# A change to a kernel

A Trainium2 kernel in raw Bass. Each change is traced through the code before it is run; then its result is given, and at the end why.

## The inputs

From the reference program:

~~~python
D_MODEL = 1024
BATCH = 1
SEQ = 256
DEPTH = 2
CONV_CH = D_MODEL // 4
CONV_WIDTH = 31
MOBA_HEADS = 4
MOBA_HEAD_DIM = D_MODEL // 16
MOBA_WIDTH = MOBA_HEADS * MOBA_HEAD_DIM
MOBA_BLOCK = 256
MOBA_TOPK = 3
MOBA_Q_CHUNK = 64
GLA_HEADS = 4
GLA_WIDTH = D_MODEL // 2
GLA_DV = GLA_WIDTH // GLA_HEADS
GLA_DK = GLA_DV // 2
GLA_GATE_RANK = 16
GLA_TAU = 16.0
GLA_CHUNK = 32
MIX_WIDTH = CONV_CH + MOBA_WIDTH + GLA_WIDTH
D_FF = 2816
FFN_CONV_WIDTH = 3
NORM_EPS = 1e-6
NEG_INF = -1e30
COL_A = 2 * CONV_CH
COL_B = 3 * MOBA_WIDTH
COL_C_Q = GLA_HEADS * GLA_DK
COL_C_K = GLA_HEADS * GLA_DK
COL_C_V = GLA_WIDTH
COL_C_G = GLA_GATE_RANK
COL_C_R = GLA_WIDTH
COL_C = COL_C_Q + COL_C_K + COL_C_V + COL_C_G + COL_C_R
IN_COLS = COL_A + COL_B + COL_C
CTX_LEN = 256
GRID_W = 64
HEAD_DIM = 64
N_HEADS = D_MODEL // HEAD_DIM
NA_HEADS = N_HEADS // 2
WA_HEADS = N_HEADS - NA_HEADS
WA_KV_HEADS = max(1, WA_HEADS // 4)
NA_KH = 8
NA_KW = 16
WA_WINDOW = 128
WA_BLOCK = 128
N_MOD = 9
def setup_inputs(seed=0):
    out = dict(first_inputs(seed))
    for name, value in second_inputs(seed + 1).items():
        if name != "x":
            out[name + "_2"] = value
    return out
def setup_inputs(seed=0):
    import zlib
    import numpy as np
    out = dict(_drawn_inputs(seed))
    spreads = {}
    factors = {'conv_b': 2.856,
     'conv_ln_b': 5.712,
     'ffn_conv_b': 2.914,
     'b_ada_2': 2.778,
     'norm_g_2': 8.0,
     'qk_norm_g_2': 8.0,
     'na_rpb_2': 8.0,
     'wa_sink_2': 8.0}
    for name, (base, spread) in spreads.items():
        noise = np.random.default_rng([zlib.crc32(name.encode()), seed]).standard_normal(out[name].shape)
        drawn = base * np.exp(spread * noise) if base else spread * noise
        out[name] = __import__('jax').numpy.asarray(drawn.astype(out[name].dtype))
    for name, factor in factors.items():
        out[name] = (out[name] * factor).astype(out[name].dtype)
    return out
~~~

## The kernel

This version passes the check below. Parts that the changes do not touch are left out, as marked.

~~~python
from contextlib import ExitStack
import numpy as np
import concourse.bass as bass
from concourse import mybir
F32 = mybir.dt.float32
F32R = mybir.dt.float32r
BF16 = mybir.dt.bfloat16
I32 = mybir.dt.int32
ALU = mybir.AluOpType
ACT = mybir.ActivationFunctionType
AX = mybir.AxisListType
P = 128
D = 1024
KT = D // P
SEQ = 256
CTX = 256
DEPTH = 2
# ... lines 18 to 24 left out
UNIT = 1024
RAW = 6
HIGH = 4
AHEAD = 3
LAG = 2
ADA_RING = 2
GROUPS = ((0, 6), (6, 11))
# ... lines 32 to 34 left out
EPS = 1e-6
# ... lines 36 to 72 left out
    def __init__(self, kind, n_units, u, l=0, blk=0, m0=0, pairs=0, ffn=0):
        self.kind, self.n_units, self.u = kind, n_units, u
        self.l, self.blk, self.m0, self.pairs, self.ffn = l, blk, m0, pairs, ffn
def make_plan():
    blocks = []
    total = dict(u=0)
    def add(kind, units, **kw):
        blocks.append(Block(kind, units, total["u"], **kw))
# ... lines 81 to 97 left out
def first_unit(kind, l, blk=0):
    return next(b.u for b in PLAN if b.kind == kind and b.l == l and b.blk == blk)
def up_unit(l, blk, ffn, m, q):
    b = next(b for b in PLAN if b.kind == "up" and (b.l, b.blk, b.ffn) == (l, blk, ffn) and b.m0 <= m < b.m0 + b.pairs)
    return b.u + 4 * (m - b.m0) + q
def down_unit(l, blk, ffn, half, j):
    b = next(b for b in PLAN if b.kind == "down" and (b.l, b.blk, b.ffn) == (l, blk, ffn)
             and b.m0 <= j < b.m0 + b.pairs)
    return b.u + half * b.pairs + j - b.m0
QB_ORDER = np.concatenate([np.arange(64) + 64 * h for t in range(4) for h in (t, t + 4)])
class Stage:
    def __init__(self, s, kind, steps, count, solo, ring, fresh, l=0, blk=0, which=0, ffn=0, old=None, kv_only=False,
                 late=False, proj=None):
        self.s, self.kind, self.steps = s, kind, steps
        self.solo, self.ring, self.fresh = solo, ring, fresh
# ... lines 113 to 118 stand in the diff
            self.early = 2 * l
        self.tok = count["tok"]
        self.v = count["v"]
        self.upd = count["upd"]
        self.sq = count["sq"]
        self.rs = count["rs"]
        self.sc = count["sc"]
        self.hr = count["hr"]
        self.pair = count["pair"]
        self.grp = count["grp"]
        self.qk = count["qk"]
        self.nm = count["nm"]
class Old:
    def __init__(self, s, ring, tok, gate):
        self.s, self.ring, self.tok, self.gate = s, ring, tok, gate
G = None
MIX1_UNITS = [0, 2, 1, 3, 10, 11, 12, G, 13, 14, 15, 16, 17, 18, G, 4, 5, G, 6, 7, 8, G, 9, G, 19, G, 20, G, 21, G, 22]
OUT_UNITS = [0, 2, 4, 6, 1, 3, 5, 7]
# ... lines 137 to 142 stand in the diff
COPY_FIRST = (4, 10, 16, 18, 23)
def make_streams():
    count = {s: dict(tok=0, v=0, upd=0, sq=0, rs=0, sc=0, hr=0, pair=0, grp=0, qk=0, nm=0) for s in "AB"}
    stages = dict(A=[], B=[])
    mode = dict(A=None, B=None)
    def add(s, kind, steps, solo, more, **kw):
        c = count[s]
        mixing = kind == "mix1" or (kind == "norm" and kw["blk"] == 1 and kw["which"] == 0)
        ring = 4 if solo and not mixing else 2
        st = Stage(s, kind, steps, c, solo, ring, mode[s] is not None and mode[s] != ring, **kw)
        mode[s] = ring
        stages[s].append(st)
        c["v"] += sum(u is not None for u in steps)
        for name, n in more.items():
            c[name] += n
        return st
    def norm(s, solo, blk, which, l, old):
        add(s, "norm", [G, G, G, G], solo, dict(tok=1, upd=1 if old else 0, sq=3, rs=1, sc=8, hr=8, nm=1), l=l,
            blk=blk, which=which, old=old)
    def ffn(s, solo, l, blk, which):
# ... lines 163 to 168 left out
        add(s, "ffn", steps, solo, dict(tok=PAIRS + 2 * len(GROUPS), pair=PAIRS), l=l, blk=blk, ffn=which)
        return Old(s, 4 if solo else 2, tok, None if blk == 1 else (l, 2 * which))
# ... lines 171 to 179 left out
    def in2(s, l, solo, kv_only, late=False):
# ... lines 181 to 189 left out
        return add(s, "in2", steps, solo, dict(tok=5 if kv_only else 9 - late, qk=n, rs=n), l=l, kv_only=kv_only,
                   late=late)
    def att2(s, l, solo, proj):
        add(s, "att2", [G] * (19 if solo else 3 * 18), solo, dict(tok=16 + proj.late, grp=16), l=l, proj=proj)
    def out2(s, l, solo):
        o = first_unit("out", l, 2)
        add(s, "out2", [o + u for u in OUT_UNITS], solo, dict(tok=2), l=l)
        return Old(s, 4 if solo else 2, count[s]["tok"] - 1, (l, 1))
    old = None
    for l in range(DEPTH):
        norm("A", True, 1, 0, l, old)
        norm("A", True, 1, 1, l, mix1(l))
        old = ffn("A", True, l, 1, 0)
    add("A", "final", [G, G, G], True, dict(tok=1, upd=1, sq=3, rs=1, nm=1), blk=1, old=old)
    for s in "AB":
        old = None
        for l in range(DEPTH):
            last = l == DEPTH - 1
            if s == "B" and last:
                norm(s, False, 2, 0, l, old)
                old = ffn(s, False, l, 2, 0)
                norm(s, False, 2, 1, l, old)
                in2(s, l, False, True)
                continue
            norm(s, False, 2, 0, l, old)
            old = ffn(s, False, l, 2, 0)
            norm(s, False, 2, 1, l, old)
            att2(s, l, last, in2(s, l, False, False, last))
            old = out2(s, l, last)
            norm(s, last, 2, 2, l, old)
            old = ffn(s, last, l, 2, 1)
        if s == "A":
            add("A", "end", [G], True, dict(upd=1), old=old)
    return stages, count
STAGES, COUNT = make_streams()
class Visit:
# ... lines 226 to 231 stand in the diff
        if visits[i].stage.kind == "norm" and visits[i].stage.early is not None:
# ... lines 233 to 238 stand in the diff
    return out
def make_order():
    todo = {s: weave([Visit(s, st, i, u) for st in STAGES[s] for i, u in enumerate(st.steps)]) for s in "AB"}
    joint = next(i for i, v in enumerate(todo["A"]) if not v.stage.solo)
    shared = {v.unit for v in todo["B"] if v.unit is not None}
    order = todo["A"][:joint]
# ... lines 245 to 252 stand in the diff
            return False
        if b[ib].stage.kind == "in2" and not b[ib].stage.kv_only and b[ib].i in A_FIRST and ia < len(a) \
                and not (a[ia].stage.kind == "att2" and a[ia].i > A_FIRST[b[ib].i]):
            return False
        u = b[ib].unit
        if u is None:
            return True
        if u not in open_units:
            return False
        ahead = len(open_units) - open_units.index(u) - 1
        return ahead >= LAG or ia >= len(a) or a[ia].unit is None or a[ia].unit not in shared
    def a_may():
        return ia < len(a) and (a[ia].unit is None or len(open_units) <= (LAG if a[ia].unit in shared else 0)) \
            and not (a[ia].stage.solo and ib < len(b)) \
            and not (a[ia].stage.kind == "in2" and a[ia].i in B_FIRST and b[ib].stage.kind == "in2"
                     and not b[ib].stage.kv_only and b[ib].i < B_FIRST[a[ia].i]) \
            and not (a[ia].stage.kind == "att2" and a[ia].i == 0 and ib < len(b) and b[ib].stage.kind == "in2"
                     and not (b[ib].i >= FIRST_KV and (len(b[ib].stage.steps) - b[ib].i) % 3 == 0))
    while ia < len(a) or ib < len(b):
        moved = False
        if a_may():
            if a[ia].unit in shared:
                open_units.append(a[ia].unit)
            order.append(a[ia])
            ia += 1
            moved = True
        if b_may():
            if b[ib].unit is not None:
                open_units.remove(b[ib].unit)
            order.append(b[ib])
            ib += 1
            moved = True
        assert moved, (ia, ib)
    units = []
    at = {}
    for v in order:
        if v.unit is None:
            continue
        if v.unit not in at:
            at[v.unit] = len(units)
            units.append(v.unit)
        v.g = at[v.unit]
        v.final = v.s == "B" or v.unit not in shared
    assert sorted(units) == list(range(TOTAL["u"]))
    return order, units
ORDER, UNITS = make_order()
FIRST_STEPS = len(STAGES["A"][0].steps)
def place_ada():
    t = 0
    for v in ORDER:
        st = v.stage
        if v.unit is None or not v.final or t >= ADA_UNITS:
            continue
        left = len(st.steps) - v.i
        if st.kind == "mix1":
            v.ada = int(left in (3, 4))
        elif st.kind == "ffn" and st.blk == 1:
            n, roomy = (v.i - 24, (1, 3, 5, 6, 7, 9, 11)) if v.i < 36 else (v.i - 56, (1, 3, 5))
            v.ada = int(n in roomy)
        elif st.kind == "ffn" and st.blk == 2:
            v.ada = int(left > 4)
        t += v.ada
        if st.kind == "ffn" and st.blk == 1 and st.l == DEPTH - 1 and left == 1:
# ... lines 316 to 321 stand in the diff
    for v in ORDER:
        if v.unit is not None:
            n[v.s] += 1
            if v.final:
                out[v.g] = (v.s, n[v.s])
    return out
FREED = visits_until()
class Group:
    def __init__(self, i, tok, q, keys, v, scale=1.0, causal=None, bias=None, window=None, sink=None, si=0, yi=0,
                 out=None, dst=None):
        self.i, self.tok, self.q, self.keys, self.v, self.scale = i, tok, q, keys, v, scale
        self.causal, self.bias, self.window = causal, bias, window
        self.sink, self.si, self.yi, self.out, self.dst = sink, si, yi, out, dst
        self.nk = SEQ * len(keys)
class Counter:
# ... lines 337 to 345 left out
class Semaphores:
    def __init__(self, new):
# ... lines 348 to 364 left out
        self.w_hi = new("w_hi")
        self.w_lo = new("w_lo")
        self.raw_in = [new(f"raw_in{i}") for i in range(RAW)]
# ... lines 368 to 397 left out
class StreamSemaphores:
    def __init__(self, new, s):
# ... lines 400 to 408 left out
        self.rstd = new("rstd" + s)
# ... lines 410 to 434 left out
    def __init__(self, name, half):
        self.name, self.half = name, half
FIRST_JOINT = next(i for i, st in enumerate(STAGES["A"]) if not st.solo)
KV_FIRST = [st.tok + 5 for st in STAGES["B"] if st.kind == "in2"]
KV_READY = [st.tok + (5 if st.kv_only else 8) for st in STAGES["B"] if st.kind == "in2"]
def build_kernel(nc, xT, ctxT, wstream, adastream, par, const, imask, cond, outT):
    with ExitStack() as ctx:
        K = 1024
        whole = (nc.sbuf_base + 31) // 32 * 32
        base = (whole + 127) // 128 * 128
        SPACE = 207 * K
        ctx.enter_context(nc.sbuf_tensor("whole", [P, SPACE // 4], F32))
        def at(name, off, shape, dt=F32, limit=SPACE):
            size = int(np.prod(shape[1:])) * (2 if dt == BF16 else 4)
# ... lines 449 to 456 stand in the diff
        small = [186 * K + 256]
        def sb(name, shape, dt=F32):
            t = at(name, small[0], shape, dt)
            small[0] += (4 * int(np.prod(shape[1:])) + 31) // 32 * 32
            return t
        PAR = sb("PAR", [P, N_PAR])
        CON = sb("CON", [P, N_CONST])
        MASKI = sb("MASKI", [P, P], I32)
        MOD = sb("MOD", [P, DEPTH, MODS, 2])
        GAIN = sb("GAIN", [P, DEPTH, 3, KT, 2])
        GATE = sb("GATE", [P, DEPTH, 3, KT, 2])
        EXPO = sb("EXPO", [P, 16])
        NS = sb("NS", [P, DEPTH, 8])
        S = Semaphores(lambda name: ctx.enter_context(nc.semaphore(name)))
        A, B = Stream("A", 0), Stream("B", 1)
        streams = dict(A=A, B=B)
        AA, AB = 72 * K + 192, 124 * K + 192
        for s, h_at, x_at, arena in ((A, 40 * K + 192, 150 * K + 256, AA), (B, 56 * K + 192, 158 * K + 256, AB)):
# ... lines 475 to 496 left out
        A.SQ = [at("SQA0", AA + 30 * K, [P, 4, SEQ]), at("SQA1", AA + 34 * K, [P, 4, SEQ])]
        B.SQ = [at("SQB0", AB + 20 * K, [P, 4, SEQ]), at("SQB1", AB, [P, 4, SEQ])]
        A.SG = at("SGA", AA + 28 * K, [P, 2 * SEQ])
        B.SG = at("SGB", AB + 24 * K, [P, 2 * SEQ])
        H0_hi, H0_lo = B.H_hi, B.H_lo
        ROOT = at("ROOT", AB, [P, SEQ])
        U = at("U", AA + 24 * K, [P, 4, SEQ])
        A.PR = at("PRA", AA + 18 * K, [P, 2, 2, 512])
        A.PTS = at("PTSA", AA + 26 * K, [P, 2, 2, 512])
        B.PR = at("PRB", AB + 18 * K, [P, 2, 2, SEQ])
        B.PTS = at("PTSB", AB + 22 * K, [P, 2, 2, SEQ])
# ... lines 508 to 537 left out
        def ps(st, tok):
            if st.ring == 4:
                return slots[tok % 4]
            return slots[tok % 2 + (2 if st.s == "B" else 0)]
# ... lines 542 to 568 left out
        def up_token(st, i, m):
            first = st.tok + (i and GROUPS[0][1] - GROUPS[0][0] + 2)
            return first + m - (st.early is not None and i == 0 and m == 0)
        def norm_token(st):
            return st.tok + (st.early is not None and st.which == 1)
        def groups1(st):
# ... lines 575 to 577 left out
            for n, (t, qt) in enumerate(((0, 0), (0, 1), (1, 0), (1, 1))):
                out.append(Group(
# ... lines 580 to 583 left out
        def groups2(s, st):
            window = con("causal", 512)[:, SEQ:2 * SEQ], con("band", 256)
            kv = [A, B] if s is A else [B]
            out = []
            for wa in range(2):
                for t in range(4):
                    for qt in range(2):
# ... lines 591 to 601 left out
                        elif s is A:
                            g.bias = (t, 2 - 2 * qt)
                        out.append(g)
            return out
        def buffers(s, st):
            return (PR1, PTS1) if st.kind == "mix1" else (s.PR, s.PTS)
        def qk_parts(s, st):
            q = [(s.Q[:, 0:4, :], 0, 0.125, 4), (s.K[:, 0:4, :], 1, 1.0, 4), (s.K[:, 4:5, :], 3, 1.0, 1),
                 (s.Q[:, 4:8, :], 2, 0.125, 4)]
            return q[1:3] if st.kv_only else q
        block = ctx.enter_context(nc.Block())
        @block.sync
        def _(sp):
            half = KT // 2
            sp.dma_start(A.X[:, 0:half, :], xT[:, 0:half, :]).then_inc(S.x_in, 16)
            sp.dma_start(A.X[:, half:KT, :], xT[:, half:KT, :]).then_inc(S.x_in, 16)
            sp.dma_start(CON[:, 0:CON_HEAD], const[:, 0:CON_HEAD]).then_inc(S.head_in, 16)
            sp.dma_start(PAR[:, 0:PAR_HEAD], par[:, 0:PAR_HEAD]).then_inc(S.head_in, 16)
            def load(g):
                if g >= RAW:
# ... lines 622 to 628 stand in the diff
                    .then_inc(S.ada_in[t % ADA_RING], 16)
            for g in range(AHEAD):
                load(g)
            sp.dma_start(CON[:, CON_HEAD:], const[:, CON_HEAD:]).then_inc(S.con_in, 16)
            sp.dma_start(PAR[:, PAR_HEAD:], par[:, PAR_HEAD:]).then_inc(S.par_in, 16)
            for g in range(AHEAD, RAW):
                load(g)
            sp.dma_start(MASKI[:, :], imask).then_inc(S.mask_in, 16)
            sp.dma_start(SC[:, :, :], cond).then_inc(S.cond_in, 16)
            sp.dma_start(B.X[:, :, :], ctxT).then_inc(S.ctx_in, 16)
            for t in range(ADA_RING):
                load_ada(t)
            t, due = ADA_RING, 0
            for v in ORDER:
                if v.final and v.g + RAW < TOTAL["u"]:
                    load(v.g + RAW)
                if v.final:
# ... lines 646 to 650 left out
            st = STAGES["A"][-1]
            sp.wait_ge(A.sem.evac, st.old.tok)
            sp.dma_start(outT[:, 0:half, :], A.X[:, 0:half, :]).then_inc(S.stored, 16)
            sp.wait_ge(A.sem.upd, st.upd + 1)
            sp.dma_start(outT[:, half:half + 2, :], A.X[:, half:half + 2, :]).then_inc(S.stored, 16)
            sp.wait_ge(A.sem.evac, st.old.tok + 1)
            sp.dma_start(outT[:, half + 2:KT, :], A.X[:, half + 2:KT, :]).then_inc(S.stored, 16)
            sp.wait_ge(S.stored, 48)
        @block.gpsimd
        def _(pool):
# ... lines 661 to 674 left out
            def norm(s, st):
# ... lines 676 to 680 left out
            def final(s, st):
# ... lines 682 to 723 left out
            table = dict(norm=norm, final=final, mix1=mix1, ffn=ffn, in2=in2, att2=att2, out2=plain, end=plain)
# ... lines 725 to 728 left out
            for v in ORDER:
                if v.i == 0:
                    at_step[v.stage] = table[v.stage.kind](streams[v.s], v.stage)
                next(at_step[v.stage])
        @block.tensor
        def _(pe):
            now = Counter()
            def open_token(s, st, tok):
                n = st.ring
                need = tok - n + 1
                if st.fresh and tok < st.tok + n:
                    need = max(need, st.tok)
                    if s is A and st.solo and st.blk == 2:
                        pe.wait_ge(B.sem.evac, COUNT["B"]["tok"])
                if s is B and tok < n:
                    pe.wait_ge(A.sem.evac, STAGES["A"][FIRST_JOINT].tok)
                wait(pe, s.sem.evac, need)
            def open_glue(n):
                wait(pe, S.glue, n - 1)
# ... lines 748 to 754 stand in the diff
                return pe.matmul(out, wh, xh, start=False, stop=stop, skip_group_check=True)
            def plain(s, st, b, q, hw):
                wl, wh = weights()
                for t in range(2):
                    for k in range(4):
                        kt = 4 * (q % 2) + k
                        if t == 0 and q < 2:
                            pe.wait_ge(s.sem.h_ready, hw(kt))
                        c = slice(256 * k + P * t, 256 * k + P * t + P)
                        mm = three(b[:, 2 * (q // 2) + t, :], wl[:, c], wh[:, c], s.H_lo[:, kt, :], s.H_hi[:, kt, :],
                                   kt == 0 and t == 0, kt == 7)
                mm.then_inc(s.sem.done, 1)
            def early(s, st, b, q):
                wl, wh = weights()
# ... lines 769 to 804 left out
            def stats(s, p, cols, rhs, width):
                for c, tiles in enumerate(cols):
                    for i, b in enumerate(tiles):
# ... lines 808 to 810 left out
            def spread(s, rs, outs):
                pe.wait_ge(s.sem.rstd, rs + 1)
# ... lines 813 to 819 left out
            def norm_sums(s, st):
                open_token(s, st, norm_token(st))
                p = ps(st, norm_token(st))
                for i, kt in enumerate((0, 4, 6)):
# ... lines 824 to 831 left out
            def norm(s, st):
# ... lines 833 to 841 left out
            def final(s, st):
# ... lines 843 to 847 left out
            def ffn(s, st):
                tok, pair = st.tok, st.pair
                first = True
                for a, b in GROUPS:
                    for m in range(a, b):
                        if st.early is not None and m == 0:
# ... lines 854 to 859 left out
                            continue
                        open_token(s, st, tok)
                        for q in range(4):
                            feat(s, st, tok, q, (lambda kt: st.hr - 8 + kt + 1) if first and q < 2 else None)
                            yield
                        first = False
# ... lines 866 to 889 left out
            def scores(s, st, g):
# ... lines 891 to 895 left out
                for n, k in enumerate(g.keys):
# ... lines 897 to 1170 left out
            def att2(s, st):
# ... lines 1172 to 1174 left out
                if s is A:
                    pe.wait_ge(B.sem.evac, KV_FIRST[st.l])
                def at(k, what):
                    if 0 <= k < n:
                        if s is A and what is scores and k == 8:
                            pe.wait_ge(s.sem.roped, st.l + 1)
                            pe.wait_ge(B.sem.evac, KV_READY[st.l])
                        what(s, st, gs[k])
                for k in range(n + 3 if st.solo else n + 2):
                    if st.solo:
# ... lines 1185 to 1193 left out
                        continue
# ... lines 1195 to 1212 left out
            table = dict(norm=norm, final=final, mix1=mix1, ffn=ffn, in2=in2, att2=att2, out2=out2, end=end)
# ... lines 1214 to 1216 left out
            for n, v in enumerate(ORDER):
                now.visit = v
                if n == FIRST_STEPS:
                    pe.wait_ge(S.con_in, 16)
                    pe.wait_ge(S.par_in, 16)
                if v.i == 0:
                    at_step[v.stage] = table[v.stage.kind](streams[v.s], v.stage)
                next(at_step[v.stage])
        @block.scalar
        def _(act):
            def split(g):
                if g >= TOTAL["u"]:
                    return
                act.wait_ge(S.raw_in[g % RAW], 16 * (g // RAW + 1))
# ... lines 1231 to 1237 stand in the diff
                if st.old is None and s is A and st.blk == 1:
                    act.wait_ge(S.x_in, 32)
                    for i in range(2):
                        if i == 0:
                            act.activation(s.SQ[0][:, :, :], s.X[:, 0:4, :], ACT.Square).then_inc(s.sem.squared, 1)
                        else:
                            act.activation(s.SQ[1][:, 0:2, :], s.X[:, 4:6, :], ACT.Square).then_inc(s.sem.squared, 1)
                            act.activation(s.SQ[1][:, 2:4, :], s.X[:, 6:8, :], ACT.Square).then_inc(s.sem.squared, 1)
                    return
                if st.old is None:
                    if s is A:
                        act.wait_ge(s.sem.fin, 1)
                    else:
                        act.wait_ge(S.ctx_in, 16)
                else:
                    act.wait_ge(s.sem.evac, st.old.tok)
                act.activation(s.SQ[0][:, :, :], s.X[:, 0:4, :], ACT.Square).then_inc(s.sem.squared, 1)
                if st.old is not None:
                    act.wait_ge(s.sem.upd, st.upd + 1)
                act.activation(s.SQ[1][:, 0:2, :], s.X[:, 4:6, :], ACT.Square).then_inc(s.sem.squared, 1)
                if st.old is not None:
                    act.wait_ge(s.sem.evac, st.old.tok + 1)
                act.activation(s.SQ[1][:, 2:4, :], s.X[:, 6:8, :], ACT.Square).then_inc(s.sem.squared, 1)
            def early_half(s, st, a, b):
                for kt in range(a, b):
                    act.activation(H0_hi[:, kt, :], s.X[:, kt, :], ACT.Copy, scale=gain_of(s, st, kt))\
                       .then_inc(S.h0_hi, 1)
            def early_squares(s, st):
                act.wait_ge(s.sem.evac, st.old.tok)
# ... lines 1267 to 1270 left out
                act.wait_ge(s.sem.evac, st.old.tok + 1)
# ... lines 1272 to 1274 left out
            def norm(s, st):
# ... lines 1276 to 1281 left out
                if st.early is not None:
                    act.wait_ge(s.sem.spread, st.rs + 1)
                    act.activation(ROOT[:, :], ps(st, norm_token(st))[:, 1, 0:SEQ], ACT.Copy).then_inc(S.root_out, 1)
                for part in range(2):
                    for kt in range(4 * part, 4 * part + 4):
                        act.wait_ge(s.sem.scaled, st.sc + kt + 1)
                        if st.blk == 1:
                            act.activation(s.H_hi[:, kt, :], s.TMP[:, kt, :], ACT.Copy).then_inc(s.sem.h_hi, 1)
# ... lines 1290 to 1293 left out
            def final(s, st):
# ... lines 1295 to 1298 left out
            def ffn(s, st):
                for i, (a, b) in enumerate(GROUPS):
                    v = st.v + (i and 6 * (GROUPS[0][1] - GROUPS[0][0]))
                    for n in range(6 * (b - a)):
                        m, j = n // 4 - 1, n % 4
                        if 0 <= m < b - a:
# ... lines 1305 to 1327 left out
                            if j == 2:
                                act.wait_ge(s.sem.hid_f32, pair + 1)
                                act.activation(s.HID[:, m, 0, :], s.HF[:, m, 1, :], ACT.Copy).then_inc(s.sem.hid_hi, 1)
# ... lines 1331 to 1348 left out
            def probs_t(s, st, g):
                act.wait_ge(s.sem.probsT, g.i + 1)
                act.activation(buffers(s, st)[1][:, g.i % 2, :, 0:g.nk], group_ps(st, g)[:, :, 0:g.nk], ACT.Copy)\
                   .then_inc(s.sem.probsT_sb, 1)
            def y_part(s, st, g):
                act.wait_ge(s.sem.pv, g.i + 1)
                act.activation(s.H_hi[g.out], ps(st, g.tok)[:, 0, 0:P], ACT.Copy).then_inc(s.sem.y_hi, 1)
            def mix1(s, st):
# ... lines 1357 to 1370 left out
                act.activation(GG[0:16, :], ps(st, tok + 1)[0:16, 0, 0:SEQ], ACT.Copy).then_inc(s.sem.evac, 1)
# ... lines 1372 to 1391 left out
                act.activation(QKG[:, :, :], blocks(st, tok + 2)[:, :, :], ACT.Copy).then_inc(s.sem.evac, 1)
# ... lines 1393 to 1398 left out
                act.activation(VG[:, :, :], ps(st, tok + 3)[:, :, :], ACT.Copy).then_inc(s.sem.evac, 1)
# ... lines 1400 to 1402 left out
                act.activation(KDT[:, :, :], glue_blocks(n0 + 1)[:, 0:2, :], ACT.Copy).then_inc(S.glue, 1)
# ... lines 1404 to 1407 left out
                for i in range(2):
                    act.wait_ge(S.d_state, 2 * l + i + 1)
                    wait(act, S.glue, n0 + 3 + i)
                    for k in range(2):
                        c = 2 * i + k
                        if c < 3:
                            out = ST[:, c + 1:c + 6:4, :, :].rearrange("p c a b -> p c (a b)")
                            a = act.activation(out, glue_blocks(n0 + 3 + i)[:, 2 * k:2 * k + 2, :], ACT.Copy)
                        else:
                            a = act.activation(flat(ST[:, 4, :, :]), glue(n0 + 3 + i)[:, k, 0:256], ACT.Copy)
# ... lines 1418 to 1422 left out
                act.activation(QK1[:, :, :], blocks(st, tok + 4)[:, :, :], ACT.Copy).then_inc(s.sem.evac, 1)
# ... lines 1424 to 1427 left out
                act.activation(OG[:, :, :], glue_blocks(n0 + 5)[:, :, :], ACT.Copy).then_inc(S.glue, 1)
# ... lines 1429 to 1432 left out
                act.activation(V1[:, :, :], ps(st, tok + 5)[:, :, 0:SEQ], ACT.Copy).then_inc(s.sem.evac, 1)
# ... lines 1434 to 1451 left out
                for h in range(4):
                    a = act.activation(SR[:, h, :], SR[:, h, :], ACT.Copy, scale=par1(f"gla_g{l}", h))
# ... lines 1454 to 1461 left out
                for half in range(2):
                    act.wait_ge(S.mix_y, 3 * l + 1 + half)
                    x = slice(4 + 2 * half, 6 + 2 * half)
                    act.activation(s.H_hi[:, x, :], s.TMP[:, x, :], ACT.Copy).then_inc(S.mix_hi, 1)
# ... lines 1466 to 1483 left out
                act.activation(s.H_hi[:, 0:2, :], s.TMP[:, 0:2, :], ACT.Copy).then_inc(S.mix_hi, 1)
                yield
                act.wait_ge(S.mix_y, 3 * l + 3)
                act.activation(s.H_hi[:, 2:4, :], s.TMP[:, 2:4, :], ACT.Copy).then_inc(S.mix_hi, 1)
# ... lines 1488 to 1513 left out
            def att2(s, st):
                gs = groups2(s, st)
                n = len(gs)
                def at(k, what, *more):
                    if 0 <= k < n:
                        what(s, st, gs[k], *more)
                for k in range(n + 3 if st.solo else n + 2):
                    if st.solo:
# ... lines 1522 to 1529 left out
                        continue
                    if s is B:
# ... lines 1532 to 1538 left out
                    yield
                    if s is A:
                        at(k, exp_half, 0)
                        at(k - 1, y_part)
                        at(k, exp_half, 1)
                    yield
            def plain(s, st):
                for _ in st.steps:
                    yield
            table = dict(norm=norm, final=final, mix1=mix1, ffn=ffn, in2=in2, att2=att2, out2=plain, end=plain)
            at_step = {}
            conditioned = False
            for n, v in enumerate(ORDER):
                if 1 <= n <= AHEAD:
                    split(n - 1)
# ... lines 1554 to 1564 stand in the diff
                    conditioned = True
        @block.vector
        def _(dve):
            count = Counter()
            ada_count = Counter()
            def step(ins):
                count.steps += 1
                ins.then_inc(S.dve_step, 1)
                dve.wait_ge(S.dve_step, count.steps)
            def split(g):
# ... lines 1575 to 1581 stand in the diff
                slot = t % ADA_RING
                if t == 0:
                    dve.wait_ge(S.cond_ready, 1)
                wait(dve, S.mod_sums, t)
                dve.wait_ge(S.ada_in[slot], 16 * (t // ADA_RING + 1))
                for b in range(2):
                    a = dve.scalar_tensor_tensor(PROD[:, b, :], A_raw[:, slot, :], 1.0, SC[:, b, :], ALU.mult, ALU.mult,
                                                 accum_out=MOD[:, t // MODS, t % MODS, b:b + 1])
                a.then_inc(S.mod_sums, 1)
                ada_count.steps = t + 1
                if (t + 1) % (3 * KT) == 0:
                    mods(t // MODS, t % MODS // (3 * KT))
            def mods(l, w):
                a = 3 * KT * w
                dve.wait_ge(S.mod_sums, MODS * l + a + 3 * KT)
# ... lines 1597 to 1604 left out
            def rstd(s, st, rs, src, n, size, eps):
                variance(s, rs, src, n, size, eps)
                refine(s, rs, n)
            def variance(s, rs, src, n, size, eps):
                dve.wait_ge(s.sem.stats, rs + 1)
                dve.tensor_scalar(s.V_[:, 0:n], src, 1.0 / size, eps, ALU.mult, ALU.add).then_inc(s.sem.var, 1)
            def refine(s, rs, n):
                dve.wait_ge(s.sem.r0, rs + 1)
                step(dve.scalar_tensor_tensor(s.T_[:, 0:n], s.R0[:, 0:n], -0.5, s.R0[:, 0:n], ALU.mult, ALU.mult))
                step(dve.tensor_tensor(s.T_[:, 0:n], s.T_[:, 0:n], s.V_[:, 0:n], ALU.mult))
                dve.scalar_tensor_tensor(s.RS[:, 0:n], s.T_[:, 0:n], 1.5, s.R0[:, 0:n], ALU.add, ALU.mult)\
                   .then_inc(s.sem.rstd, 1)
# ... lines 1617 to 1637 left out
            def finish_update(s, st):
                if st.old is None:
                    return
                dve.wait_ge(s.sem.done, st.v)
                wait(dve, s.sem.evac, st.old.tok)
                update_half(s, st.old, st.old.gate, st.old.tok, 1, 0).then_inc(s.sem.upd, 1)
                update_half(s, st.old, st.old.gate, st.old.tok, 1, 1).then_inc(s.sem.evac, 1)
# ... lines 1645 to 1654 left out
                for kt in range(a, b):
                    dve.wait_ge(S.h0_hi, KT * st.early + kt + 1)
                    dve.scalar_tensor_tensor(H0_lo[:, kt, :], s.X[:, kt, :], gain_of(s, st, kt),
                                             H0_hi[:, kt, :].bitcast(F32), ALU.mult, ALU.subtract)\
                       .then_inc(S.h0_ready, 1)
            def rooted(s, st, b):
                dve.wait_ge(s.sem.done, st.v + 4)
                dve.wait_ge(S.root_out, st.early + 1)
                dve.tensor_tensor(b[:, :, :], b[:, :, :], bcast_mid(ROOT[:, :], 4), ALU.mult).then_inc(S.rooted, 1)
            def norm(s, st):
                tok = norm_token(st)
                p = ps(st, tok)
                if st.early is not None:
                    early_low(s, st, 0, 4)
                finish_update(s, st)
# ... lines 1670 to 1678 stand in the diff
                def low(kt):
                    dve.wait_ge(s.sem.h_hi, st.sc + kt + 1)
                    if st.blk == 1:
                        a = dve.tensor_tensor(s.H_lo[:, kt, :], s.TMP[:, kt, :], s.H_hi[:, kt, :].bitcast(F32),
                                              ALU.subtract)
                    else:
                        a = dve.scalar_tensor_tensor(s.H_lo[:, kt, :], s.TMP[:, kt, :], shift_of(s, st, kt),
                                                     s.H_hi[:, kt, :].bitcast(F32), ALU.add, ALU.subtract)
                    a.then_inc(s.sem.h_ready, 1)
                if st.blk == 2:
                    dve.wait_ge(S.gain_ready, 3 * st.l + st.which + 1)
                root = p[:, 1, 0:SEQ]
                if st.early is None:
                    dve.wait_ge(s.sem.spread, st.rs + 1)
                else:
# ... lines 1694 to 1711 left out
            def final(s, st):
# ... lines 1713 to 1716 left out
                rstd(s, st, st.rs, p[:, 0, 0:2], 2, D, EPS)
# ... lines 1718 to 1725 left out
            def ffn(s, st):
                gate = None if st.blk == 1 else (st.l, 2 * st.ffn)
                for i, (a, b) in enumerate(GROUPS):
                    first = st.tok + (i and GROUPS[0][1] - GROUPS[0][0] + 2)
                    v = st.v + (i and 6 * (GROUPS[0][1] - GROUPS[0][0]))
                    for n in range(6 * (b - a)):
                        m, j = n // 4 - 1, n % 4
                        if n == 0 and i:
                            update(s, st, gate, first - 1, 1, v)
                        if n == 5 * (b - a):
                            update(s, st, gate, first + b - a, 0, v + n)
# ... lines 1737 to 1823 left out
            def mix1(s, st):
# ... lines 1825 to 1951 left out
                rstd(s, st, st.rs, ps(st, tok + 7)[:, 0, 0:8], 8, P, EPS)
# ... lines 1953 to 1985 left out
                rstd(s, st, st.rs + 1, ln[:, 0, 0:2], 2, 2 * P, LN_EPS)
# ... lines 1987 to 1994 left out
                rstd(s, st, st.rs + 2, moba[:, 0, 0:8], 8, 64, EPS)
# ... lines 1996 to 2041 left out
            def in2(s, st):
# ... lines 2043 to 2048 left out
                def sums(n, t):
                    variance(s, st.rs + n, ps(st, tok + t)[:, 0, 0:4 * parts[n][3]], 4 * parts[n][3], 64, EPS)
                def roots(n):
                    refine(s, st.rs + n, 4 * parts[n][3])
# ... lines 2053 to 2143 left out
            def att2(s, st):
# ... lines 2145 to 2148 left out
                def at(k, what):
                    if 0 <= k < n:
                        what(s, st, gs[k])
                for k in range(n + 3 if st.solo else n + 2):
                    if st.solo:
# ... lines 2154 to 2156 left out
                        if k == 1:
                            variance(s, pr.rs + 3, ps(st, st.tok)[:, 0, 0:16], 16, 64, EPS)
# ... lines 2159 to 2163 left out
                        if k == 1:
                            refine(s, pr.rs + 3, 16)
# ... lines 2166 to 2169 left out
                        continue
# ... lines 2171 to 2189 left out
                    yield
            def end(s, st):
                finish_update(s, st)
                yield
            table = dict(norm=norm, final=final, mix1=mix1, ffn=ffn, in2=in2, att2=att2, out2=out2, end=end)
            dve.wait_ge(S.x_in, 32)
            dve.wait_ge(S.head_in, 32)
            at_step = {}
            for n, v in enumerate(ORDER):
                if 2 <= n < 2 + AHEAD:
                    split(n - 2)
                if n == FIRST_STEPS:
                    dve.wait_ge(S.par_in, 16)
                    dve.wait_ge(S.con_in, 16)
# ... lines 2204 to 2217 stand in the diff
    C_ = np.zeros((P, N_CONST), np.float32)
    def put(name, a):
        o = _par["c_" + name]
        a = a.reshape(a.shape[0], -1)
        C_[:a.shape[0], o:o + a.shape[1]] = a
    p = np.arange(P)
    put("ident", np.eye(P))
    put("ones", np.ones((P, 2)))
    put("mean256", np.full((P, P), 1.0 / 256))
    put("two", np.stack([p < 64, p >= 64], 1))
    k = np.arange(SEQ)
    q = p[:, None, None] + P * np.arange(2)[None, :, None]
    put("causal", np.where(k[None, None] <= q, 0.0, BIG))
    put("band", np.where(k[None] >= p[:, None], 0.0, BIG))
# ... lines 2232 to 2276 left out
def _stream(a):
    out = np.empty((TOTAL["u"], P, UNIT), np.float32)
    at = [0]
    def unit(block):
        n = block.shape[0] // P
        out[at[0]].reshape(P, n, UNIT // n)[:] = block.reshape(n, P, UNIT // n).transpose(1, 0, 2)
# ... lines 2283 to 2287 left out
    for st in PLAN:
        assert at[0] == st.u, (st, at)
# ... lines 2290 to 2315 left out
    return out.reshape(-1, UNIT)
def kernel(**inputs):
# ... lines 2318 to 2322 left out
    w_ada = a["w_ada_2"].reshape(DEPTH, D, MODS, P).transpose(0, 2, 3, 1)
    arrays = {
        "xT": a["x"][0].T.reshape(KT, P, SEQ).transpose(1, 0, 2),
        "ctxT": a["ctx_2"][0].T.reshape(KT, P, CTX).transpose(1, 0, 2),
        "wstream": _stream(a),
        "adastream": w_ada.reshape(-1, UNIT),
# ... lines 2329 to 2331 left out
        "cond": np.broadcast_to(np.stack([a["c_2"][0], a["c_ctx_2"]]), (P, 2, D)),
# ... lines 2333 to 2335 left out
    args = [nc.dram_tensor(n, v.shape, _mybir.dt.from_np(v.dtype), kind="ExternalInput").ap()
            for n, v in arrays.items()]
    args.append(nc.dram_tensor("outT", (P, KT, SEQ), F32, kind="ExternalOutput").ap())
# ... lines 2339 to 2341 left out
    return np.ascontiguousarray(got.transpose(2, 1, 0).reshape(1, SEQ, D))
~~~

## The check

Each version is built for the chip and then run in the instruction-level simulator with its race detector on. The run must end, and the outputs must be finite and agree with the reference within bounds. A version can fail by a data race, a semaphore race, a deadlock, NaN or inf, wrong values, a read of memory that it has not written, or a refusal by the build. The simulator fills memory that was never written with NaN and refuses most reads of bytes that still belong to an earlier tile. The race detector takes semaphore waits and drains, with what follows from them, as order. Queue order serves between TensorE's matmuls and transposes, except in the row-tile case below; on another engine it does not order a compute instruction's write after an earlier compute instruction's read, whatever the distance. It also counts as data races, when nothing orders them, two engines on one PSUM bank and 32-partition quadrant, reads included; two matmuls from different row tiles of one tiling mode into one bank and quadrant; and two Pool instructions in which different Q7 cores both read or both write the same 16 partitions, the cores being counted from each operand's start partition. A wait on an engine's compute instruction covers its earlier compute instructions. Most reads of SBUF or PSUM bytes last written under another tensor's name are refused, padding included.

## Change 1, to the kernel above

~~~diff
--- before.py
+++ after.py
@@ -113,6 +113,7 @@
         self.l, self.blk, self.which, self.ffn, self.old, self.kv_only = l, blk, which, ffn, old, kv_only
         self.late, self.proj = late, proj
         self.early = None
+        self.split_in = []
         if (blk == 1 and kind == "norm" or kind == "mix1") and l + which > 0:
             self.early = 2 * l + which - 1
         if blk == 1 and kind == "ffn":
@@ -137,6 +138,7 @@
 MIX1_OUT = [1, G, 3, G, 5, G, 7, G, G, 0, 2, 4, 6]
 GLUE = 13
 LATE_BIAS = 6
+ASIDE = 64
 FIRST_KV = 17
 B_FIRST = {24: 21, 25: 23}
 A_FIRST = {24: 3, 25: 5}
@@ -226,6 +228,9 @@
     def __init__(self, s, stage, i, unit):
         self.s, self.stage, self.i, self.unit = s, stage, i, unit
         self.g, self.final, self.ada = None, False, 0
+        self.hi_first, self.hi_last, self.lo_first, self.lo_last = [], [], [], []
+def at_seam(st):
+    return st.kind == "norm" and not st.solo and st.old is not None
 def weave(visits):
     out, i = [], 0
     while i < len(visits):
@@ -233,6 +238,9 @@
             n, u = visits[i:i + 4], visits[i + 4:i + 8]
             out += [n[0], u[0], u[1], n[1], u[2], n[2], u[3], n[3]]
             i += 8
+        elif visits[i].s == "A" and at_seam(visits[i].stage):
+            out += visits[i:i + 3] + [visits[i + 4], visits[i + 3]]
+            i += 5
         else:
             out.append(visits[i])
             i += 1
@@ -245,8 +253,20 @@
     a, b = todo["A"][joint:], todo["B"]
     open_units = []
     ia = ib = 0
+    after = {}
+    n = 0
+    for st in STAGES["A"]:
+        if at_seam(st):
+            follow = STAGES["A"][STAGES["A"].index(st) + 1]
+            after[n] = next(i for i, v in enumerate(a) if v.stage is follow and v.i == 0), \
+                next(i for i, v in enumerate(a) if v.stage is follow and v.i == 1)
+            n += 1
+    seams = [st for st in STAGES["B"] if at_seam(st)]
+    assert len(seams) == n
     def b_may():
         if ib >= len(b):
+            return False
+        if at_seam(b[ib].stage) and b[ib].i < 2 and ia <= after[seams.index(b[ib].stage)][b[ib].i]:
             return False
         if ia < len(a) and a[ia].stage.kind == "att2" and a[ia].i == 0 and b[ib].stage.kind == "in2" \
                 and b[ib].i >= FIRST_KV and (len(b[ib].stage.steps) - b[ib].i) % 3 == 0:
@@ -316,6 +336,28 @@
             assert t == 3 * KT, t
     assert t == ADA_UNITS, t
 place_ada()
+def place_splits():
+    for v in ORDER:
+        if not v.final:
+            continue
+        g = v.g + AHEAD
+        v.hi_first.append(g)
+        copy_first = v.stage.kind == "in2" and v.i in COPY_FIRST
+        (v.lo_last if copy_first else v.lo_first).append(g)
+    b = [v for v in ORDER if v.s == "B"]
+    for n, v in enumerate(b):
+        if not (at_seam(v.stage) and v.i == 0):
+            continue
+        last, first, here = b[n - 1], b[n + 4], ORDER.index(v)
+        assert last.final and first.final and first.i == 0
+        for w in ORDER[ORDER.index(last):here]:
+            v.hi_last += w.hi_first
+            v.stage.split_in += w.lo_first
+            w.hi_first, w.lo_first = [], []
+        if first.g == last.g + 1:
+            b[n + 3].hi_first, first.hi_first = first.hi_first, []
+            b[n + 3].lo_first, first.lo_first = first.lo_first, []
+place_splits()
 def visits_until():
     n = dict(A=0, B=0)
     out = {}
@@ -449,8 +491,9 @@
             assert off + size <= limit - (base - whole), (name, off, size)
             return nc.alloc_sbuf_tensor_at(name, shape, dt, offset=base + off)
         W_hi = at("W_hi", 0, [P, HIGH, UNIT], F32R)
-        W_raw = at("W_raw", 16 * K, [P, RAW, UNIT])
-        W_lo = at("W_lo", 16 * K, [P, RAW, UNIT], F32R)
+        raw_at = [16 * K + 4 * K * i + (ASIDE if i == RAW - 1 else 0) for i in range(RAW)]
+        W_raw = [at(f"W_raw{i}", o, [P, UNIT]) for i, o in enumerate(raw_at)]
+        W_lo = [at(f"W_lo{i}", o, [P, UNIT], F32R) for i, o in enumerate(raw_at)]
         A_raw = at("A_raw", 166 * K + 256, [P, ADA_RING, UNIT])
         PROD = at("PROD", 174 * K + 256, [P, 2, UNIT], BF16)
         SC = at("SC", 178 * K + 256, [P, 2, D])
@@ -622,7 +665,7 @@
                     s, n = FREED[g - RAW]
                     sp.wait_ge(streams[s].sem.done, n)
                 u = UNITS[g]
-                sp.dma_start(W_raw[:, g % RAW, :], wstream[u * P:u * P + P, :]).then_inc(S.raw_in[g % RAW], 16)
+                sp.dma_start(W_raw[g % RAW][:, :], wstream[u * P:u * P + P, :]).then_inc(S.raw_in[g % RAW], 16)
             def load_ada(t):
                 wait(sp, S.mod_sums, t - ADA_RING + 1)
                 sp.dma_start(A_raw[:, t % ADA_RING, :], adastream[P * t:P * t + P, :])\
@@ -748,7 +791,7 @@
             def weights():
                 g = now.visit.g
                 pe.wait_ge(S.w_lo, g + 1)
-                return W_lo[:, g % RAW, :], W_hi[:, g % HIGH, :]
+                return W_lo[g % RAW][:, :], W_hi[:, g % HIGH, :]
             def three(out, wl, wh, xl, xh, start, stop):
                 pe.matmul(out, wl, xh, start=start, stop=False, skip_group_check=True)
                 pe.matmul(out, wh, xl, start=False, stop=False, skip_group_check=True)
@@ -1231,7 +1274,7 @@
                 if g >= HIGH:
                     s, n = FREED[g - HIGH]
                     act.wait_ge(streams[s].sem.done, n)
-                act.activation(W_hi[:, g % HIGH, :], W_raw[:, g % RAW, :], ACT.Copy).then_inc(S.w_hi, 1)
+                act.activation(W_hi[:, g % HIGH, :], W_raw[g % RAW][:, :], ACT.Copy).then_inc(S.w_hi, 1)
             def evacuated(s, tok):
                 wait(act, s.sem.evac, tok)
             def squares(s, st):
@@ -1554,11 +1597,13 @@
                 if n == FIRST_STEPS:
                     act.wait_ge(S.con_in, 16)
                     act.wait_ge(S.par_in, 16)
-                if v.final:
-                    split(v.g + AHEAD)
+                for g in v.hi_first:
+                    split(g)
                 if v.i == 0:
                     at_step[v.stage] = table[v.stage.kind](streams[v.s], v.stage)
                 next(at_step[v.stage])
+                for g in v.hi_last:
+                    split(g)
                 if not conditioned and v.stage.kind == "mix1":
                     act.wait_ge(S.cond_in, 16)
                     act.activation(SC[:, :, :], SC[:, :, :], ACT.Silu).then_inc(S.cond_ready, 1)
@@ -1575,7 +1620,7 @@
                 if g >= TOTAL["u"]:
                     return
                 dve.wait_ge(S.w_hi, g + 1)
-                dve.tensor_tensor(W_lo[:, g % RAW, :], W_raw[:, g % RAW, :], W_hi[:, g % HIGH, :].bitcast(F32),
+                dve.tensor_tensor(W_lo[g % RAW][:, :], W_raw[g % RAW][:, :], W_hi[:, g % HIGH, :].bitcast(F32),
                                   ALU.subtract).then_inc(S.w_lo, 1)
             def ada():
                 t = ada_count.steps
@@ -1670,9 +1715,17 @@
                 if st.early is not None:
                     early_low(s, st, 4, 8)
                 add_squares(s, st)
-                yield
-                rstd(s, st, st.rs, p[:, 0, 0:2], 2, D, EPS)
-                yield
+                if st.split_in:
+                    for g in st.split_in:
+                        split(g)
+                    variance(s, st.rs, p[:, 0, 0:2], 2, D, EPS)
+                    yield
+                    refine(s, st.rs, 2)
+                    yield
+                else:
+                    yield
+                    rstd(s, st, st.rs, p[:, 0, 0:2], 2, D, EPS)
+                    yield
                 def scale(kt):
                     dve.scalar_tensor_tensor(s.TMP[:, kt, :], s.X[:, kt, :], gain_of(s, st, kt), root, ALU.mult,
                                              ALU.mult).then_inc(s.sem.scaled, 1)
@@ -2204,14 +2257,13 @@
                     for l in range(DEPTH):
                         o = _par[f"sink{l}"]
                         step(dve.tensor_scalar(NS[:, l, :], PAR[:, o:o + 8], -1.0, None, ALU.mult))
-                copy_first = v.stage.kind == "in2" and v.i in COPY_FIRST
-                if v.final and not copy_first:
-                    split(v.g + AHEAD)
+                for g in v.lo_first:
+                    split(g)
                 if v.i == 0:
                     at_step[v.stage] = table[v.stage.kind](streams[v.s], v.stage)
                 next(at_step[v.stage])
-                if v.final and copy_first:
-                    split(v.g + AHEAD)
+                for g in v.lo_last:
+                    split(g)
                 for _ in range(v.ada):
                     ada()
 def _constants():
~~~

### Trace

1. The diff, hunk by hunk.
 - `Stage.split_in = []`: a list per stage.
 - `ASIDE = 64`: a byte offset.
 - `Visit` gets four split lists; `at_seam` selects non-solo norms with `old`; `weave` places A's follow-up step 0 before norm step 3.
 - `make_order`: `after`, `seams`, and a new gate in `b_may`.
 - `place_splits`: lists the unit splits for ACT and DVE and moves some at B's seams.
 - `W_raw`, `W_lo`: one tensor per slot, slot 5 shifted by 64 bytes; the load, `weights` and both `split`s index the lists.
 - ACT loop: `hi_first` before the step, `hi_last` after it.
 - DVE norm: with `split_in`, the splits and `variance` move into step 0, and `refine` stays in step 1.
 - DVE loop: `lo_first`, `lo_last`.

2. Space. Slots 0 to 4 keep 16K, 20K, 24K, 28K, 32K. Slot 5 is 36K+64 to 40K+64. The next printed tensor base is `h_at` = 40K+192, so 128 bytes remain. Start 64 is a multiple of 4, legal for fp32. Lines 475 to 496 are left out and could place something in the gap; nothing printed does.

3. Names. `W_raw[i]` is written by the DMA and read by ACT and DVE; `W_lo[i]` is written by DVE over the same bytes and read by PE. Both lists use the same `raw_at`, so each element is subtracted in place as before. Reuse is held by `FREED[g - RAW]` on the loading queue, and a done matmul implies `w_lo`. No byte is read under the wrong name.

4. Seam counts. A: layer 0 which 1 and which 2, layer 1 which 0 and which 1 (layer 1 which 2 is solo; the first norm has no `old`). That is 4. B: layer 0 which 1, 2; layer 1 which 0, 1: 4. `assert len(seams) == n` holds, and the pairs match in order.

5. Can the gate leave neither stream able to move? Take a shared ffn with last unit U. A emits U, making three open; B takes U-2. A n0, B U-1. A n1, B U (the `a[ia].unit is None` branch admits it). A n2; B n0 is held. A u0, B n0. A n3; B n1 is held as u1 is not out. A u1, B n1. A u2 makes three open, B n2. A is blocked by LAG; B n3, then B u0 with `ahead` = 2. The stream moves on. For the last seam, where B's in2 is `kv_only`, A's unshared units need no open units, and B has emptied the list by then. The `B_FIRST` and `att2` gates concern steps after A's step 1. No stall is found.

6. `weave` runs A's u0 ahead of A's n3. Does u0 need what n3 writes? A first unit covers `kt = 4 * (q % 2) + k`, tiles 0 to 3 in `plain`; `ffn` waits per tile. ACT's norm loop handles tiles in two parts of four, fitting n2 and n3. The DVE body, lines 1694 to 1711, and `in2`'s PE body are left out. In the printed ffn code, n = 0 gives m = -1, so neither ACT nor DVE does pair work at u0.
 The PSUM token: norm holds tok t, the follow-up opens t+1 in ring 2 and needs evac t, not the norm's own evac. The norm's evac may therefore come in n3. No cycle arises from it.

7. `place_splits` in that trip. `last` = B U, whose list is [U+3]. Visits from `last` to B n0 are B U, A n2, A u0. U+3 moves to after ACT's B n0 and into DVE's B n0. `first.g` = U+1, so its split, U+4, moves from B u0 to B n3. PE needs U+1 at A u0 and U+2 at A u1; those were split at B U-2 and B U-1. U+3 is first needed at A u2, after B n0. The counts on `w_hi` and `w_lo` remain ascending: U+3, then U+4, then U+5.
 In the kv_only case A u0 is itself final, so U+4 also moves into B n0; the list is [U+3, U+4]. It needs `FREED[U]`, which is B's own last visit, earlier on PE. A u1 needs U+2, done earlier.

8. ACT at B n0: `squares` waits for `evac` and `upd` from DVE's `finish_update`, which DVE issues before it waits on `w_hi`. Then ACT runs U+3's split, needing `FREED[U-1]`, and DVE proceeds. The order is squares, add_squares and the split on both sides, so neither waits on a later instruction of the other.

9. `variance` in step 0 waits for `stats`. Does PE produce that before it needs something DVE issues later? PE's sequence is A u0, B n0, A n3, A u1, B n1. If the sums came in PE's B n1, PE would pass A u1 first, which wants tiles 4 to 7 that DVE makes in A n3, behind the waiting `variance`; that would be a deadlock. If they come in B n0, PE needs only squares and add_squares, both already issued. PE's `norm`, lines 833 to 841, is left out. What is printed is that `norm_sums` opens the token itself and is a routine separate from `spread`, that the old DVE `rstd` sat in step 1 after `add_squares` in step 0, and that `spread` waits for `rstd` from that step. Sums in step 0 and spread in step 1 fit; sums in step 1 are not shown. This is left as the chief uncertainty.

10. Data of the split variance. `V_`, `T_`, `R0`, `RS` are per stream, so A's work between B n0 and B n1 touches other tensors. `refine` waits `r0`, which follows ACT's wait on `var`, covering the DVE write of `V_` before its read; the Trainium skill says DVE queue order alone does not make a same-engine read-after-write safe, and here a semaphore chain does. PSUM: B uses slots 2 and 3, A slots 0 and 1, and `stats` separates PE's write from DVE's read. `var` and `rstd` increments keep their order and number.

11. W_hi reuse: the ACT write of slot (U+3) % 4 follows `FREED[U-1]`, whose matmul waited `w_lo`, so DVE's read of the old slot is done too. The moved U+4 at B n3 waits `FREED[U]`. Closed by the wait in `split`.

12. Weighing. Order, counts, space and slot reuse close on printed lines. The riskiest new access is `variance` reading `p` in B n0; `dve.wait_ge(s.sem.stats, rs + 1)` closes its race, and its liveness rests on the left-out PE norm body, for which sums in step 0 is the fitting reading. No certain fault was reached; the forecast is a pass, with deadlock as the main alternative.

Verdict before the run: it passes the check (chance of passing: 75 in 100).

### Result

The version passed the check. It also gave the right result on a Trainium2 chip.

## Why change 1 passed

A near version deadlocked:

~~~text
DeadlockException: Deadlock detected!
simulate(): machine quiescent with 40 timeline(s) still parked — deadlock:
  core 0 I-1287: parked on SemWait { wait: SyncWait { sync_type: semaphore, id: 156, ant_name: Some("doneA"), wait_mode: sem_ge_imm, wait_value: Some(420), wait_reg: None }, receive_overhead_ns: 0 }
  core 0 I-1787: parked on SemWait { wait: SyncWait { sync_type: semaphore, id: 197, ant_name: Some("varB"), wait_mode: sem_ge_imm, wait_value: Some(9), wait_reg: None }, receive_overhead_ns: 35 }
[cut]
~~~

From that version to this one (the hunks that bear on the fault; 6 others are left out):

~~~diff
--- before.py
+++ after.py
@@ -348,12 +349,13 @@
         if not (at_seam(v.stage) and v.i == 0):
             continue
-        last, first = b[n - 1], b[n + 4]
+        last, first, here = b[n - 1], b[n + 4], ORDER.index(v)
         assert last.final and first.final and first.i == 0
-        v.hi_last += last.hi_first
-        v.stage.split_in = last.lo_first
-        last.hi_first, last.lo_first = [], []
-        b[n + 3].hi_first += first.hi_first
-        b[n + 3].lo_first += first.lo_first
-        first.hi_first, first.lo_first = [], []
+        for w in ORDER[ORDER.index(last):here]:
+            v.hi_last += w.hi_first
+            v.stage.split_in += w.lo_first
+            w.hi_first, w.lo_first = [], []
+        if first.g == last.g + 1:
+            b[n + 3].hi_first, first.hi_first = first.hi_first, []
+            b[n + 3].lo_first, first.lo_first = first.lo_first, []
 place_splits()
 def visits_until():
~~~

`S.w_hi` and `S.w_lo` are counts: `dve.wait_ge(S.w_hi, g + 1)` means unit g only if splits are issued in ascending g. The change moves splits, so it could most easily break where A's step between B's last unit and B's norm has a split of its own.

That is the seam before B's `kv_only` in2. Where A's step there is final, the near version moved only `last.hi_first` and `last.lo_first` and left that step's split U+4 in place, ahead of U+3. DVE would then wait for a count of U+5 while U+3 stands in B's norm step, behind ACT's squares, which wait for DVE's update. The near version also moved `first`'s split forward with no test that the unit follows directly.

Here `for w in ORDER[ORDER.index(last):here]` takes every split in between, in order, and `if first.g == last.g + 1` limits the second move. At the other three seams both versions agree.

The message fits: `varB` 9 is rs 8 plus 1, counting four norms and in2's four parts before it (its n is left out). That is this norm. The `doneA` 420 wait is likely a split or load waiting for A; the cut message names no engine or cycle. The `ASIDE` hunks only move slots. The rule comes from the code.

The trace in hindsight. Step 7 decided it: it found that A's u0 is final in the `kv_only` case and that U+4 moves with U+3, keeping the counts ascending. It applied the guard `if first.g == last.g + 1` where `first.g` is U+1, but did not follow it at the `kv_only` seam, nor what happens there without it. The recounted numbers hold: four seams, 128 bytes, U+3 and U+4. Step 10 names ACT as the engine that waits on `var`, which no printed line shows. In the cycle above ACT stands at its squares' wait on `upd`, so the parked `varB` wait must belong to another engine; the chain through `r0` that the step relies on does not depend on which. 

Step 6 rested on `plain` for the follow-up's first unit, whose own body is left out, and steps 8 and 9 on left-out norm bodies. The simulator pass settles that none of these closes a cycle there. The separate right result on the chip covers that run.

To carry over. When weight splits counted by one semaphore are moved between steps of two interleaved streams, list every split between the old and new place at each seam, above all where the other stream's step is final, and check that units are still issued in ascending order.
